# A change to a kernel

A Trainium2 kernel in Tile. Each change is traced through the code before it is run; then its result is given, and at the end why.

## The inputs

From the reference program:

~~~python
D_MODEL = 1024
BATCH = 1
SEQ = 512
DEPTH = 1
HEAD_DIM = 64
NSA_HEADS = 8
NSA_KV_GROUPS = 2
NSA_GROUP = NSA_HEADS // NSA_KV_GROUPS
NSA_WIDTH = NSA_HEADS * HEAD_DIM
NSA_KV_WIDTH = NSA_KV_GROUPS * HEAD_DIM
CMP_BLOCK = 32
CMP_STRIDE = 16
CMP_SPAN = CMP_BLOCK // CMP_STRIDE
CMP_HIDDEN = 256
SLC_BLOCK = 64
SLC_RATIO = SLC_BLOCK // CMP_STRIDE
SLC_TOPK = 16
OVERLAP_W = (1, 2, 2, 2, 1)
WINDOW = 512
WIN_QBLOCK = 128
REL_BUCKETS = 32
REL_MAX_DIST = 128
RWKV_HEADS = 8
RWKV_WIDTH = RWKV_HEADS * HEAD_DIM
LORA_W = 64
LORA_A = 64
LORA_G = 128
GN_EPS = 64e-5
D_FF = 2816
CONV_WIDTH = 3
RMS_EPS = 1e-6
NEG_INF = -1e30
FORCE = 1e9
RWKV_SIZES = (RWKV_WIDTH, RWKV_WIDTH, RWKV_WIDTH, LORA_W, LORA_A, LORA_G)
RWKV_IN_WIDTH = sum(RWKV_SIZES)
RWKV_SPLITS = tuple(np.cumsum(RWKV_SIZES)[:-1].tolist())
IN_WIDTH = sum(IN_SIZES)
IN_SPLITS = tuple(np.cumsum(IN_SIZES)[:-1].tolist())
kernel_name = 'hybrid_nsa_rwkv7_convffn'
~~~

The reference program's inputs, by name, type and shape:

~~~text
x: float32 [1, 512, 1024]
attn_norm_g: float32 [1, 1024]
w_in: float32 [1, 1024, 5144]
rel_bias: float32 [32, 8]
q_norm_g: float32 [1, 64]
k_norm_g: float32 [1, 64]
cmp_pe_k: float32 [1, 32, 64]
cmp_w1_k: float32 [1, 2048, 256]
cmp_w2_k: float32 [1, 256, 64]
cmp_pe_v: float32 [1, 32, 64]
cmp_w1_v: float32 [1, 2048, 256]
cmp_w2_v: float32 [1, 256, 64]
rwkv_mu: float32 [1, 1792]
rwkv_w0: float32 [1, 512]
rwkv_w2: float32 [1, 64, 512]
rwkv_a0: float32 [1, 512]
rwkv_a2: float32 [1, 64, 512]
rwkv_g2: float32 [1, 128, 512]
rwkv_k_k: float32 [1, 512]
rwkv_k_a: float32 [1, 512]
rwkv_r_k: float32 [1, 8, 64]
rwkv_ln_g: float32 [1, 512]
rwkv_ln_b: float32 [1, 512]
w_proj_a: float32 [1, 512, 1024]
w_proj_b: float32 [1, 512, 1024]
w_out: float32 [1, 1024, 1024]
ffn_norm_g: float32 [1, 1024]
w_up: float32 [1, 1024, 5632]
conv_w: float32 [1, 3, 5632]
conv_b: float32 [1, 5632]
w_down: float32 [1, 2816, 1024]
~~~

## The kernel

This version passes the check below. Parts that the changes do not touch are left out, as marked.

~~~python
import math
from contextlib import ExitStack
import numpy as np
import concourse.bass as bass
import concourse.tile as tile
from concourse import mybir
from concourse._compat import with_exitstack
F32 = mybir.dt.float32
F32R = mybir.dt.float32r
I32 = mybir.dt.int32
AF = mybir.ActivationFunctionType
ALU = mybir.AluOpType
AX = mybir.AxisListType
PSUM = bass.MemoryType.PSUM
DRAM = bass.MemoryType.DRAM
S = 512
D = 1024
NT = S // 128
KT = D // 128
DH = 64
H = 8
NH2 = H // 2
C = 64
NCH = S // C
DFF = 2816
NF = DFF // 128
NCMP = 31
NEG = -1e30
NGA = 1
NGB = 7
DECAY = math.exp(-0.5)
O_Q, O_KC, O_VC, O_KS, O_VS, O_KW, O_VW, O_GATE, O_RWKV, O_GA, O_GB = (
    0, 512, 640, 768, 896, 1024, 1152, 1280, 1304, 3096, 4120)
W_SW = O_RWKV - O_KS
ROWS = {}
# ... lines 36 to 41 left out
NROWS = _n
NR0 = ROWS["ffn_norm_g"][0]
DBG = {}
def consts_array():
    p = np.arange(128)
    q = np.arange(128)
    ident = np.eye(128)
    s, t = p[:, None] % C, q[None, :] % C
    mask = np.where(q[None, :] < C, s < t, s <= t)
    ones = (p[:, None] // DH) == (q[None, :] // DH)
    cmask = p[:, None] >= np.arange(32)[None, :] * 16 + 31
    return np.concatenate([ident, mask, ones, cmask], axis=1).astype(np.float32)
def onehot_array():
    def bucket(n):
        m = np.maximum(n, 1).astype(np.float32)
        ratio = np.log(m / np.float32(16)) / np.float32(math.log(8.0))
        large = np.minimum(16 + (ratio * np.float32(16)).astype(np.int32), 31)
        return np.where(n < 16, n, large)
    dist = 255 - np.arange(384)
    oh = np.zeros((33, dist.size), np.float32)
    ok = dist >= 0
    oh[bucket(np.maximum(dist, 0)), np.arange(dist.size)] = ok
    oh[32] = ~ok
    return oh
@with_exitstack
def hybrid_block(ctx: ExitStack, tc: tile.TileContext, A: dict, out: bass.AP):
    nc = tc.nc
    v, sc, te = nc.vector, nc.scalar, nc.tensor
    NWARM = 22
    def dbg(name, ap):
        if name in DBG:
            nc.sync.dma_start(DBG[name], ap)
    x_in = A["x"][0]
    w_in = A["w_in"][0]
    cp = ctx.enter_context(tc.tile_pool(name="const", bufs=1))
    ps = ctx.enter_context(tc.tile_pool(name="psum", bufs=1, space=PSUM))
    hp = ctx.enter_context(tc.tile_pool(name="hT", bufs=1))
    dp = ctx.enter_context(tc.tile_pool(name="dram", bufs=1, space=DRAM))
    wp = ctx.enter_context(tc.tile_pool(name="w", bufs=1))
    def pool(name, side="left"):
        cm = tc.tile_pool(name=name, bufs=1, side=side)
        return cm, cm.__enter__()
    def close(cm):
        cm.__exit__(None, None, None)
    def bank(tag, bufs, shape=(128, 512)):
        return ps.tile(list(shape), F32, name="ps_" + tag, tag=tag, bufs=bufs)
    def mmb():
        return bank("mm", 4)
    def pa():
        return bank("a", 2)
    def pb():
        return bank("b", 2)
    def mm(o, l, r, start, stop):
        te.matmul(o, lhsT=l, rhs=r, start=start, stop=stop)
    def act(o, i, f=AF.Copy, **kw):
        sc.activation(o, i, f, **kw)
    def tt(o, a, b, op):
        v.tensor_tensor(o, a, b, op=op)
    def ts(o, a, s1, s2, op0=ALU.mult, op1=ALU.add):
        if s2 is None:
            v.tensor_scalar(o, a, s1, None, op0=op0)
        else:
            v.tensor_scalar(o, a, s1, s2, op0=op0, op1=op1)
    def stt(o, a, s, b, op0=ALU.mult, op1=ALU.add):
        v.scalar_tensor_tensor(o, a, s, b, op0=op0, op1=op1)
    kc = cp.tile([128, 416], F32, name="kc")
    ident, mask, ones, cmask = kc[:, 0:128], kc[:, 128:256], kc[:, 256:384], kc[:, 384:416]
    prm = cp.tile([128, NROWS], F32, name="prm")
    cw = cp.tile([128, 4, 2 * NF], F32, name="cw")
    xp_cm, xp = pool("x")
    xt = xp.tile([128, NT, D], F32, name="xt")
    eps1 = xp.tile([128, 1], F32, name="eps1")
    v.memset(eps1, 1e-6)
    one = xp.tile([128, 1], F32, name="one")
    v.memset(one, 1.0)
    act(one, one, AF.Sqrt)
    pr0 = xp.tile([8, 128], F32, name="pr0")
# ... lines 119 to 122 left out
    pra = xp.tile([NR0, 128], F32, name="pra")
    for name in ("rwkv_mu", "rwkv_w0", "rwkv_a0", "rwkv_k_k", "rwkv_k_a", "rwkv_r_k", "rwkv_ln_g", "rwkv_ln_b"):
        r0, n = ROWS[name]
        src = A[name]
        if name == "rwkv_r_k":
            src = src.rearrange("l h d -> l (h d)")
        nc.gpsimd.dma_start(pra[r0:r0 + n], src[0].rearrange("(r p) -> r p", p=128))
    nc.gpsimd.dma_start(kc[:, 128:416], A["consts"][:, 128:416])
    ang = cp.tile([128, 8], F32, name="ang")
    pt = pa()
    te.transpose(pt[:, 0:8], pr0, ident[0:8, 0:8])
    v.tensor_copy(ang, pt[:, 0:8])
    def col(name, i=0):
        r0, n = ROWS[name]
        return prm[:, r0 + i:r0 + i + 1]
    def cols(name):
        r0, n = ROWS[name]
        return prm[:, r0:r0 + n]
    def rstd(ap, n, eps=1e-6, tag=""):
        p, w = ap.shape
        m, y = (cp.tile([128, 32], F32, name=k, tag=k + tag, bufs=2)[0:p, 0:w] for k in ("rs_m", "rs_y"))
        ts(m, ap, 1.0 / n, eps)
        ts(ap.bitcast(I32), m.bitcast(I32), -0.5, float(0x5f3759df))
        for i in range(3):
            tt(y, ap, ap, ALU.mult)
            stt(y, y, -0.5, m, ALU.mult, ALU.mult)
            stt(ap, y, 1.5, ap, ALU.add, ALU.mult)
    def square_sums(ss, h, xt, t, hf):
        cs = slice(512 * hf, 512 * hf + 512)
        act(h[:, cs], xt[:, t, cs], AF.Square, accum_out=ss[:, t, hf:hf + 1])
    def pair_transposes(gcols, hh, hl, hs, pair):
        cs = slice(256 * pair, 256 * pair + 256)
        pts = [pa(), pa(), pb(), pb()]
        def part(k):
            return pts[k % 4][:, 256 * (k // 4):256 * (k // 4) + 256]
        for j in range(4):
            for k in (j, j + 4):
                for i in range(2):
                    te.transpose(part(k)[:, 128 * i:128 * i + 128], hs[2 * pair + i][:, 128 * k:128 * k + 128], ident)
        for k in range(KT):
            act(hh[:, k, cs], part(k), AF.Copy, scale=gcols[:, k:k + 1])
            stt(hl[:, k, cs], part(k), gcols[:, k:k + 1], hh[:, k, cs].bitcast(F32), ALU.mult, ALU.subtract)
    def norm_tiles(pool_):
        return (cp.tile([128, NT, 2], F32, name="ss", tag="ss"),
                [pool_.tile([128, D], F32, name="h", tag="h", bufs=NT) for _ in range(NT)])
    hh = hp.tile([128, KT, S], F32R, name="hh", tag="hh")
    hl = hp.tile([128, KT, S], F32R, name="hl", tag="hl")
    def weight_tiles():
        def cols(w, o, kt=KT, eng=v):
            return w[:, o:o + 128], kt, 128, eng
        def rows(w, o, n, kt=KT, eng=v):
            step = 1024 // n
            for i, k0 in enumerate(range(0, kt, step)):
                kn = min(step, kt - k0)
                yield w[128 * k0:128 * (k0 + kn), o:o + n], kn, n, eng[i] if type(eng) is list else eng
# ... lines 178 to 184 left out
        yield from rows(w_in, O_Q, 512, eng=[v, pool_, ("spare", pool_), v])
        yield cols(w_in, O_VC)
        yield from rows(w_in, O_KS, 256, eng=[v, ("spare", v)])
        for m in range(NGA):
            yield cols(w_in, O_GA + 128 * m)
        yield from rows(w_in, O_KW, 280, eng=pool_)
        for m in range(NGA, KT):
            if m < 4:
                for s4 in range(m if m > NGA else 0, m + 1):
                    for s_ in "kv":
                        yield A["cmp_w1_" + s_][0][512 * s4:512 * s4 + 512], 4, 256, None
            yield cols(w_in, O_GA + 128 * m)
        for m in range(NGB):
# ... lines 198 to 213 left out
    def wload():
        nxt = next(wtiles, None)
        if nxt is not None:
            src, kt, n, eng = nxt
            raw = wp.tile([128, kt, n], F32, name="raw", tag="raw", bufs=3)
            nc.sync.dma_start(raw, src.rearrange("(k p) n -> p k n", p=128))
            loads.append((raw, kt, n, eng))
    def wsplit():
        if loads and urgent and loads[0][3] != ():
            with tc.high_priority():
                wsplit_()
        else:
            wsplit_()
    urgent = []
    def wsplit_():
        if loads:
            raw, kt, n, eng = loads.pop(0)
            if eng is None:
                ahead.append(raw)
                return
            if type(eng) is tuple:
                eng = eng[1]
                hi, lo = (spare[:, i].rearrange("p (k n) -> p k n", n=n) for i in range(2))
                act(hi, raw)
            else:
                hi = wp.tile([128, kt, n], F32R, name="whi", tag="whi", bufs=2)
# ... lines 240 to 243 left out
                lo = wp.tile([128, kt, n], F32R, name="wlo", tag="wlo", bufs=2)
            eng.tensor_tensor(lo, raw, hi.bitcast(F32), op=ALU.subtract)
            ahead.append((hi, lo))
    def wnext(kt, n):
        wload()
        if loads and loads[0][3] != ():
            wsplit()
        w = ahead.pop(0)
        assert list((w if type(w) is not tuple else w[0]).shape) == [128, kt, n]
        return w
    _, hs = norm_tiles(xp)
    ssx = xp.tile([128, NT], F32, name="ssx")
# ... lines 256 to 258 left out
    def rstd2(r):
        m, y, z = (xp.tile([128, 2], F32, name=k, tag=k, bufs=2) for k in ("rx_m", "rx_y", "rx_z"))
        act(y, r, AF.Sqrt, scale=1.0 / D, bias=eps1)
        ts(m, r, 1.0 / D, 1e-6)
        v.reciprocal(y, y)
        tt(z, y, y, ALU.mult)
        stt(z, z, -0.5, m, ALU.mult, ALU.mult)
        stt(r, z, 1.5, y, ALU.add, ALU.mult)
    def scaled(eng, t, c0=0, n=D):
        o, i, r = hs[t][:, c0:c0 + n], xt[:, t, c0:c0 + n], ssx[:, t:t + 1]
        if eng is sc:
            act(o, i, AF.Copy, scale=r)
        else:
            ts(o, i, r, None)
    with tc.manual_schedule(engines={getattr(mybir.EngineType, e) for e in ("PE", "Activation", "DVE", "Pool")}):
        warm = pb()
        for i in range(NWARM):
            te.transpose(warm[:, 0:128], ident, ident)
# ... lines 277 to 279 left out
        for t in (2, 3):
            act(hs[t], xt[:, t], AF.Square, accum_out=ssx[:, t:t + 1])
        pts = [mmb() if k < 4 else pa() if k < 6 else pb() for k in range(KT)]
        def turn(t, k):
            te.transpose(pts[k][:, 128 * t:128 * t + 128], hs[t][:, 128 * k:128 * k + 128], ident)
# ... lines 285 to 289 left out
        hi = wp.tile([128, KT, 128], F32R, name="whi", tag="whi", bufs=2)
        lo = wp.tile([128, KT, 128], F32R, name="wlo", tag="wlo", bufs=2)
# ... lines 292 to 301 left out
        for k in range(KT):
            turn(2, k)
            turn(3, k)
            act(hh[:, k], pts[k], AF.Copy, scale=ang[:, k:k + 1])
            stt(hl[:, k], pts[k], ang[:, k:k + 1], hh[:, k].bitcast(F32), ALU.mult, ALU.subtract)
        p0 = mmb()
        nlo = 0
        for k in range(KT):
            mm(p0, hi[:, k], hh[:, k], k == 0, False)
            mm(p0, hi[:, k], hl[:, k], False, False)
            for _ in range((0, 0, 1, 1, 2, 1, 1, 2)[k]):
                mm(p0, lo[:, nlo], hh[:, nlo], False, nlo == KT - 1)
                nlo += 1
            if k == 6:
                pt = pa()
                te.transpose(pt[:, 0:NR0], pra, ident[0:NR0, 0:NR0])
                v.tensor_copy(prm[:, 0:NR0], pt[:, 0:NR0])
        assert nlo == KT
    omm = cp.tile([128, 14], F32, name="omm")
    ts(omm, cols("rwkv_mu"), -1.0, 1.0)
    w0h = cp.tile([128, 4], F32, name="w0h")
    ts(w0h, cols("rwkv_w0"), 0.5, None)
    kah = cp.tile([128, 4], F32, name="kah")
    ts(kah, cols("rwkv_k_a"), 0.5, None)
    a0h = cp.tile([128, 4], F32, name="a0h")
    ts(a0h, cols("rwkv_a0"), 0.5, None)
    oma = cp.tile([128, 4], F32, name="oma")
    ts(oma, cols("rwkv_k_a"), -0.5, 1.0)
    dbg("hh", hh.bitcast(F32))
    dbg("hl", hl.bitcast(F32))
    close(xp_cm)
    def run(g):
        while True:
            try:
                next(g)
            except StopIteration as e:
                return e.value
    def dense_fm_g(xh, xl, kt=KT):
        hi, lo = wnext(kt, 128)
        p = mmb()
        for k in range(kt):
            mm(p, hi[:, k], xh[:, k], k == 0, False)
            mm(p, hi[:, k], xl[:, k], False, False)
            if 4 * k == 3 * kt - 4:
                yield
        for k in range(kt):
            mm(p, lo[:, k], xh[:, k], False, k == kt - 1)
        return p
    def dense_fm(xh, xl, kt=KT):
        return run(dense_fm_g(xh, xl, kt))
    gp_cm, gp = pool("tb", "right")
    ab_cm, abp = pool("ab", "right")
# ... lines 354 to 356 left out
    AR = mp.tile([128, NH2, NCH, 2, C], F32, name="AR", tag="AR")
    AB = abp.tile([128, NCH, NH2, 2, 128], F32, name="AB")
    BKT = rp.tile([128, NCH, NH2, 2, DH], F32, name="BKT")
    UV = rp.tile([128, NCH, NH2, 2, DH], F32, name="UV")
    BO = gp.tile([128, 4, S], F32, name="BO", tag="BO")
    PC = rp.tile([128, NH2, NCH], F32, name="PC")
    sg = gp.tile([128, S], F32, name="sg", tag="sg")
    g2 = gp.tile([128, 512], F32, name="g2", tag="g2")
    scanm = tp.tile([128, NCH, C], F32, name="scanm")
    v.memset(scanm, 1.0)
    v.memset(scanm[:, :, 0:1], 0.0)
    wa = tp.tile([128, 512], F32, name="wa")
    nc.gpsimd.dma_start(wa[0:64], A["rwkv_w2"][0])
    nc.gpsimd.dma_start(wa[64:128], A["rwkv_a2"][0])
    nc.gpsimd.dma_start(g2, A["rwkv_g2"][0])
    def shift_mix(p, m, dst):
        mu = col("rwkv_mu", m)
        act(dst, p, AF.Copy, scale=omm[:, m:m + 1])
        stt(dst[:, 1:], p[:, :-1], mu, dst[:, 1:])
    def t2(name, bufs=1):
        return tp.tile([128, S], F32, name=name, tag=name, bufs=bufs)
    xw = t2("xw")
    shift_mix(p0, 12, xw)
    act(xw[0:64], xw[0:64], AF.Tanh)
    shift_mix(dense_fm(hh, hl), 13, sg)
    act(sg, sg, AF.Tanh, scale=0.5)
    ts(sg, sg, 0.25, 0.25)
    prb = tp.tile([NROWS - NR0, 128], F32, name="prb")
    for name, (r0, n) in ROWS.items():
        if r0 >= NR0:
            r0 -= NR0
            src = A[name]
            if name.startswith("cmp_pe"):
                src = src.rearrange("l a d -> l (a d)")
            if n == 1:
                nc.gpsimd.dma_start(prb[r0:r0 + 1, 0:64], src)
                nc.gpsimd.dma_start(prb[r0:r0 + 1, 64:128], src)
            else:
                nc.gpsimd.dma_start(prb[r0:r0 + n], src[0].rearrange("(r p) -> r p", p=128))
    cr = tp.tile([88, 2, 128], F32, name="cr")
    nc.gpsimd.dma_start(cr[0:44, 0], A["conv_w"][0, 0].rearrange("(r p) -> r p", p=128))
    nc.gpsimd.dma_start(cr[44:88, 0], A["conv_w"][0, 1].rearrange("(r p) -> r p", p=128))
    nc.gpsimd.dma_start(cr[0:44, 1], A["conv_w"][0, 2].rearrange("(r p) -> r p", p=128))
    nc.gpsimd.dma_start(cr[44:88, 1], A["conv_b"][0].rearrange("(r p) -> r p", p=128))
    def chunks(ap):
        return ap.rearrange("p (c t) -> p c t", t=C)
    def late_params():
        pt = pa()
        te.transpose(pt[:, 0:NROWS - NR0], prb, ident[0:NROWS - NR0, 0:NROWS - NR0])
        v.tensor_copy(prm[:, NR0:NROWS], pt[:, 0:NROWS - NR0])
        ts(qg8, col("q_norm_g"), 0.125, None)
        pt = pa()
        te.transpose(pt[:, 0:88], cr[:, 0], ident[0:88, 0:88])
        te.transpose(pt[:, 88:176], cr[:, 1], ident[0:88, 0:88])
        v.tensor_copy(cw.rearrange("p a f -> p (a f)"), pt[:, 0:176])
    qg8 = cp.tile([128, 1], F32, name="qg8")
    L = {}
    def front(p):
        cs = slice(128 * p, 128 * p + 128)
        kx = t2("kx", 2)
        pk = dense_fm(hh, hl)
        zw, za = pa(), pb()
        mm(zw, wa[0:64, cs], xw[0:64], True, True)
        mm(za, wa[64:128, cs], xw[64:128], True, True)
        shift_mix(pk, 4 + p, kx)
        cl = t2("cl")
        act(cl, zw, AF.Tanh, scale=0.5, bias=w0h[:, p:p + 1])
        aa = t2("aa", 2)
        act(aa, za, AF.Tanh, scale=0.5, bias=a0h[:, p:p + 1])
        ts(cl, cl, -0.5 * DECAY, -0.5 * DECAY)
        cum = t2("cum")
        v.tensor_tensor_scan(out=cum, data0=scanm.rearrange("p c t -> p (c t)"), data1=cl, initial=0.0,
                             op0=ALU.mult, op1=ALU.add)
        ep = tp.tile([128, NCH, C + 1], F32, name="ep", tag="ep", bufs=2)
        v.memset(ep[:, :, 0:1], 1.0)
        act(ep[:, :, 1:], chunks(cum), AF.Exp)
        pi = t2("pi", 2)
        act(pi, cum, AF.Exp, scale=-1.0)
        v.tensor_copy(PC[:, p, :, None], ep[:, :, C:C + 1])
        L[p] = dict(kx=kx, aa=aa, ep=ep, pi=pi)
    def norms(p):
        kx = L[p]["kx"]
        kk = t2("kk", 2)
        act(kk, kx, AF.Square, scale=col("rwkv_k_k", p))
        ss = pa()
        mm(ss, ones, kk, True, True)
        rn = t2("rn", 2)
        ts(rn, ss, 1e-24, None, op0=ALU.max)
        act(rn, rn, AF.Ln)
        act(rn, rn, AF.Exp, scale=-0.5)
        L[p].update(kk=kk, rn=rn)
    def receptance(p):
        rx = t2("rx", 2)
        shift_mix(dense_fm(hh, hl), p, rx)
        L[p]["rx"] = rx
    def values_of(p):
        vx = t2("vx")
        shift_mix(dense_fm(hh, hl), 8 + p, vx)
        L[p]["vx"] = vx
    def values_tok(p):
        vx = L[p]["vx"]
        pt = pb()
        for i in range(4):
            te.transpose(pt[:, 128 * i:128 * i + 128], vx[:, 128 * i:128 * i + 128], ident)
        for r in range(2):
            for cc in range(2):
                act(UV[64 - 64 * r:128 - 64 * r, cc::2, p, r, :],
                    pt[64 * cc:64 * cc + 64].rearrange("p (c r d) -> p c r d", r=2, d=DH)[:, :, r, :])
    def vectors(p):
        kx, aa, ep, pi, kk, rn, rx, vx = (L[p][k] for k in ("kx", "aa", "ep", "pi", "kk", "rn", "rx", "vx"))
        stt(AR[:, p, :, 1, :], chunks(rx), 1.0, ep[:, :, 1:], ALU.mult, ALU.mult)
        stt(kk, kx, col("rwkv_k_k", p), rn, ALU.mult, ALU.mult)
        stt(AR[:, p, :, 0, :], chunks(kk), -1.0, ep[:, :, 0:C], ALU.mult, ALU.mult)
        stt(kk, aa, 1.0, kk, ALU.add, ALU.mult)
        bh = tp.tile([128, NCH, 3, C], F32, name="bh", tag="bh")
        stt(bh[:, :, 0, :], chunks(kk), 0.5, chunks(pi), ALU.mult, ALU.mult)
        v.tensor_copy(bh[64:128, :, 2, :], bh[64:128, :, 0, :])
        ts(aa, aa, kah[:, p:p + 1], oma[:, p:p + 1])
        stt(kx, kx, 1.0, aa, ALU.mult, ALU.mult)
        stt(bh[:, :, 1, :], chunks(kx), 1.0, chunks(pi), ALU.mult, ALU.mult)
        tv = t2("tv")
        stt(tv, rx, col("rwkv_r_k", p), kx, ALU.mult, ALU.mult)
        L[p]["bh"] = bh
        bs = pa()
        mm(bs, ones, tv, True, True)
        tt(BO[:, p], bs, vx, ALU.mult)
    def gram(p):
        bh = L[p]["bh"]
        ptr = [pb(), pa()]
        for c in range(NCH):
            for r in range(2):
                rs = slice(64 * r, 64 * r + 64)
                te.transpose(ptr[r][:, 64 * c:64 * c + 64], bh[rs, c, r:r + 2].rearrange("p a t -> p (a t)"),
                             ident[rs, rs])
        for r in range(2):
            act(BKT[:, :, p, r, :], ptr[r].rearrange("p (c j) -> p c j", c=NCH))
        for c0 in range(0, NCH, 4):
            ptr = [mmb(), mmb()] if c0 else [pb(), pa()]
            for i in range(4):
                for r in range(2):
                    rs = slice(64 * r, 64 * r + 64)
                    mm(ptr[r][:, 128 * i:128 * i + 128], bh[rs, c0 + i, r:r + 2].rearrange("p a t -> p (a t)"),
                       AR[rs, p, c0 + i].rearrange("p a t -> p (a t)"), True, True)
            for r in range(2):
                tt(AB[:, c0:c0 + 4, p, r, :], ptr[r].rearrange("p (c t) -> p c t", c=4),
                   mask[:, None, :].to_broadcast([128, 4, 128]), ALU.mult)
    front(0)
    norms(0)
    receptance(0)
    values_of(0)
    late_params()
    for p in range(NH2):
        if p + 1 < NH2:
            front(p + 1)
            norms(p + 1)
        values_tok(p)
        vectors(p)
        if p + 1 < NH2:
            receptance(p + 1)
        gram(p)
        if p + 1 < NH2:
            values_of(p + 1)
        if p + 2 == NH2:
            kcp = dense_fm(hh, hl)
    dbg("AR", AR)
    dbg("BO", BO)
    close(tp_cm)
    m2_cm, m2 = pool("mix2")
    sg_cm, sgp = pool("sig")
    spare = sgp.tile([128, 2, 1024], F32R, name="spare", tag="sg0")
    sg1 = sgp.tile([128, 4, S], F32, name="sg1", tag="sg1")
    tp_cm, tp = pool("rinv")
    ABq = [AB.rearrange("p c a r t -> p (c a) r t")[:, :, g, :] for g in range(2)]
    inv = tp.tile([128, 2, 32, 32], F32, name="inv", tag="inv")
    Nn, Tn = inv[:, 0], inv[:, 1]
    nc.gpsimd.memset(Tn, 0.0)
    nc.gpsimd.memset(Tn.rearrange("p t s -> p (t s)")[:, 0:1024:33], 1.0)
    for g in range(2):
        for b in range(2):
            r = 64 * g + 32 * b
            v.transpose(Nn[r:r + 32].rearrange("p t s -> p t s"),
                        ABq[g][r:r + 32, :, 32 * b:32 * b + 32].rearrange("p q t -> p t q"))
    for k in range(31):
        m, n = 31 - k, k + 1
        tm = tp.tile([128, 256], F32, name="Tm", tag="Tm")
        tmv = tm[:, 0:m * n].rearrange("p (t s) -> p t s", s=n)
        stt(tmv, Nn[:, k + 1:, k:k + 1].to_broadcast([128, m, n]), 1.0,
            Tn[:, k:k + 1, 0:n].to_broadcast([128, m, n]), ALU.mult, ALU.mult)
        stt(Tn[:, k + 1:, 0:n], tmv, 1.0, Tn[:, k + 1:, 0:n], ALU.mult, ALU.add)
    def dense_tok_g(n, xh, xl, kt=KT):
        banks = [mmb() for _ in range(NT)]
        step = 1024 // n
        tiles = [list(range(k0, min(k0 + step, kt))) for k0 in range(0, kt, step)]
        def passes(parts, ts_):
            for part in range(2):
                for ks, w in parts:
                    for i, k in enumerate(ks):
                        for t in ts_:
                            qs = slice(128 * t, 128 * t + 128)
                            if part == 0:
                                mm(banks[t][:, 0:n], xh[:, k, qs], w[0][:, i], k == 0, False)
                                mm(banks[t][:, 0:n], xl[:, k, qs], w[0][:, i], False, False)
                            else:
                                mm(banks[t][:, 0:n], xh[:, k, qs], w[1][:, i], False, k == kt - 1)
                    if len(ts_) > 1:
                        yield
# ... lines 563 to 565 left out
        for t in range(NT):
            yield from passes(last, [t])
            if t < NT - 1:
                yield
        return banks
    def dense_tok(*a, **kw):
        return run(dense_tok_g(*a, **kw))
    QK = m2.tile([128, 4096], F32, name="QK", tag="QK")
    qn = QK[:, 0:2048].rearrange("p (t c) -> p t c", t=NT)
    kn = QK[:, 2048:3072].rearrange("p (t b c) -> p t b c", t=NT, b=2)
    Dc = QK[:, 3072:4096].rearrange("p (a g t) -> p a g t", a=2, g=2)
    vt = m2.tile([128, NT, 2, 128], F32, name="vt")
    gts = m2.tile([128, NT, 24], F32, name="gts")
    qss = m2.tile([128, NT, 8], F32, name="qss")
    kss = m2.tile([128, 2, NT, 2], F32, name="kss")
    KC = m2.tile([128, 2, 2, 32], F32R, name="KC")
    def heads(ap):
        return ap.rearrange("p (h d) -> p h d", d=DH)
    def windows(a, p):
        for g in range(2):
            for r in range(2):
                act(Dc[64 * r:64 * r + 64, a, g, :], p[64 * g:64 * g + 64, r::2])
    windows(0, kcp)
    urgent.append(1)
    bq = dense_tok(512, hh, hl)
    for t in range(NT):
        act(qn[:, t], bq[t])
        for h in range(H):
            act(QK[:, 2048 + 64 * h:2112 + 64 * h], bq[t][:, 64 * h:64 * h + 64], AF.Square,
                accum_out=qss[:, t, h:h + 1])
    windows(1, dense_fm(hh, hl))
    oh, rbx, vb = QK[0:33, 2048:2432], QK[0:33, 2440:2448], QK[0:8, 2560:2944]
    nc.gpsimd.memset(rbx[32:33], NEG)
    sc.dma_start(rbx[0:32], A["rel_bias"])
    sc.dma_start(oh, A["onehot"])
    pt = pa()
    mm(pt[0:8, 0:384], rbx, oh, True, True)
    act(vb, pt[0:8, 0:384])
    vd = dp.tile([8, 16 * 385], F32, name="vd")
    sc.dma_start(vd.rearrange("h (i m) -> h i m", m=385)[:, :, 0:384], vb[:, None, :].to_broadcast([8, 16, 384]))
    def kv_proj(b, n):
        bkv = yield from dense_tok_g(n, hh, hl)
        for t in range(NT):
            act(kn[:, t, b], bkv[t][:, 0:128])
            for g in range(2):
                act(bkv[t][:, 384:448], bkv[t][:, 64 * g:64 * g + 64], AF.Square, accum_out=kss[:, b, t, g:g + 1])
            act(vt[:, t, b], bkv[t][:, 128:256])
            if b == 1:
                act(gts[:, t], bkv[t][:, 256:280], AF.Tanh, scale=0.5)
        if b == 1:
            norm_keys(1)
    def norm_keys(b):
        rstd(kss[:, b].rearrange("p t h -> p (t h)"), DH)
        for t in range(NT):
            nc.gpsimd.tensor_tensor(heads(kn[:, t, b]), heads(kn[:, t, b]),
                                    kss[:, b, t, :, None].to_broadcast([128, 2, DH]), op=ALU.mult)
    run(kv_proj(0, 256))
    sg0 = sgp.tile([128, 4, S], F32, name="sg0", tag="sg0")
# ... lines 624 to 632 left out
    def half(g, b):
        return slice(64 * g + 32 * b, 64 * g + 32 * b + 32)
    def below(q0):
        ptr = [pa(), pb()]
        for i in range(16):
            for g in range(2):
                mm(ptr[g][half(g, 1), 32 * i:32 * i + 32], ABq[g][half(g, 0), q0 + i, 32:64], Y1[half(g, 0), q0 + i],
                   True, True)
        for g in range(2):
            act(Y1[half(g, 1), q0:q0 + 16].rearrange("p q s -> p (q s)"), ptr[g][half(g, 1)])
    def left(q0):
        ptr = [pa(), pb()]
        for i in range(16):
            for g in range(2):
                mm(ptr[g][half(g, 0), 32 * i:32 * i + 32], Y1[half(g, 1), q0 + i], ABq[g][half(g, 1), q0 + i, 32:64],
                   True, True)
        for g in range(2):
            act(ABq[g][half(g, 0), q0:q0 + 16, 32:64], ptr[g][half(g, 0)].rearrange("p (q t) -> p q t", t=32))
    fill = kv_proj(1, 280)
    urgent.clear()
    with tc.manual_schedule(engines={mybir.EngineType.PE, mybir.EngineType.Pool}):
        for m in range(NGA):
            act(siga[m], dense_fm(hh, hl))
        below(0)
        below(16)
# ... lines 658 to 673 left out
    def compress():
        Rk = [sg1[:, 2 * a:2 * a + 2].rearrange("p m s -> p (m s)").rearrange("p (j g n) -> p j g n", j=16, g=2)
              for a in range(2)]
        for a, s_ in enumerate("kv"):
            v.memset(Rk[a][:, :, :, 31:32], 0.0)
            r0 = ROWS["cmp_pe_" + s_][0]
            for g in range(2):
                dv = Dc[:, a, g].rearrange("p (n j) -> p j n", j=8)
# ... lines 682 to 688 left out
        kcs = cp.tile([32, 2], F32, name="kcs")
        yield
        hx = mmb()[:, 0:256]
        for s4 in range(4):
# ... lines 693 to 697 left out
            if s4 == 1:
                for a, s_ in enumerate("kv"):
                    nc.sync.dma_start(cw2[:, a], A["cmp_w2_" + s_][0].rearrange("(m p) d -> p m d", p=128))
            yield
        act(hid, hx, AF.Square)
        ts(hid, hid, 0.044715, 1.0)
        tt(hid, hid, hx, ALU.mult)
        act(hid, hid, AF.Tanh, scale=math.sqrt(2.0 / math.pi))
        stt(hid, hid, 1.0, hx, ALU.add, ALU.mult)
        yield
# ... lines 708 to 717 left out
        for g in range(2):
            for e in range(2):
                bs = slice(64 * g + 32 * e, 64 * g + 32 * e + 32)
                for m in range(2):
                    mm(kc_ps[bs, 128:192], hidT[:, m, 1, 32 * g:32 * g + 32], cw2[:, 1, m], m == 0, m == 1)
        for g in range(2):
            for e in range(2):
                bs = slice(64 * g + 32 * e, 64 * g + 32 * e + 32)
                act(vcb[bs, 2 * g + e], kc_ps[bs, 128:192], AF.Copy, scale=0.5)
        for g in range(2):
            act(kcd[:, g, 0], kc_ps[0:32, 64 * g:64 * g + 64], AF.Copy, scale=0.5)
            act(kcd[:, g, 1], kcd[:, g, 0], AF.Square, accum_out=kcs[:, g:g + 1])
        rstd(kcs, DH)
        for g in range(2):
            ts(kcd[:, g, 1], kcd[:, g, 0], kcs[:, g:g + 1], None)
            ts(kcd[:, g, 0], kcd[:, g, 0], kcs[:, g:g + 1], None)
        yield
        pt = mmb()
        for g in range(2):
            te.transpose(pt[:, 32 * g:32 * g + 32], kcd[:, g].rearrange("p a d -> p (a d)"), ident[0:32, 0:32])
        ptv = pt[:, 0:64].rearrange("p (g n) -> p g n", g=2)
        act(KC[:, :, 0], ptv, AF.Copy, scale=kg)
        stt(KC[:, :, 1], ptv, kg, KC[:, :, 0].bitcast(F32), ALU.mult, ALU.subtract)
    def group_norm(c0, Ys):
        n1 = tp.tile([128, H], F32, name="n1", tag="n1", bufs=2)
        bc = n1[:, :, None].to_broadcast([128, H, DH])
        v.tensor_reduce(n1, Ys, axis=AX.X, op=ALU.add)
        ts(n1, n1, -1.0 / DH, None)
        tt(Ys, Ys, bc, ALU.add)
        sq = tp.tile([128, H, DH], F32, name="sq", tag="o", bufs=2)
# ... lines 748 to 751 left out
        yield
        qs = slice(C * c0, C * c0 + 128)
        pt = pa()
        gg = pb()
        o = tp.tile([128, NH2, 128], F32, name="o", tag="o", bufs=2)
        for p in range(NH2):
            ps_ = slice(128 * p, 128 * p + 128)
            te.transpose(pt[:, ps_], Ys[:, 2 * p:2 * p + 2].rearrange("p h d -> p (h d)"), ident)
            mm(gg[:, ps_], g2[:, ps_], sg[:, qs], True, True)
        for p in range(NH2):
            act(o[:, p], pt[:, 128 * p:128 * p + 128], AF.Identity, scale=col("rwkv_ln_g", p),
                bias=col("rwkv_ln_b", p))
        tt(o, o, BO[:, :, qs], ALU.add)
        tt(BO[:, :, qs], o, gg.rearrange("p (a t) -> p a t", a=NH2), ALU.mult)
    def fill_chain():
        cp_ = compress()
# ... lines 768 to 771 left out
        yield from kv1
        ts(gts, gts, 0.25, 0.25)
        yield
        for m in range(NGA, KT):
            next(cp_, None)
            act(siga[m], (yield from dense_fm_g(hh, hl)))
            yield
        assert next(cp_, 0) == 0
        for m in range(NGB):
            act(tb[m], (yield from dense_fm_g(hh, hl)))
            yield
    ABf = AB.rearrange("p c a r t -> p (c a r t)")
    BT = ABf[:, 0:H * S].rearrange("p (h n) -> p h n", h=H)
    tb = [ABf[:, S * (H + m):S * (H + m) + S] for m in range(KT)]
    BC = cp.tile([128, 2, 2, 2, 56], F32, name="BC")
    def bias_rows(a):
        o = 127 - 16 * a
        nc.sync.dma_start(BT[16 * a:16 * a + 16, :, 256:512],
                          vd[:, 0:16 * 384].rearrange("h (i m) -> i h m", m=384)[:, :, o:o + 256])
    def bias_compressed():
        nc.gpsimd.memset(BC.rearrange("p j g e n -> p (j g e) n")[:, :, 31:56], NEG)
        for j in range(2):
            src = BT.rearrange("p (g j e) n -> p j g e n", g=2, j=2)[:, j]
            v.tensor_copy(BC[:, j, :, :, 0:15], src[:, :, :, 256:257].to_broadcast([128, 2, 2, 15]))
            v.tensor_copy(BC[:, j, :, :, 15:31], src[:, :, :, 271:512:16])
    fill = fill_chain()
    def hsl(r, n=64):
        return slice(64 * r, 64 * r + n)
    def x_own(c, X):
        for p in range(NH2):
            for r in range(2):
                o = hsl(1 - r)
                mm(X[hsl(r), 64 * p:64 * p + 64], AB[o, c, p, r, 0:64], UV[o, c, p, r, :], p == 0,
                   c == 0 and p == NH2 - 1)
    with tc.manual_schedule(engines={mybir.EngineType.PE}):
        M0 = Ys = gn = None
        X = pb()
        x_own(0, X)
        next(fill, None)
        for c in range(NCH):
            Y = pa()
# ... lines 813 to 820 left out
            Xs = tp.tile([128, NH2, DH], F32, name="Xs", tag="Xs", bufs=2)
            v.tensor_copy(Xs, X[:, 0:256].rearrange("p (a d) -> p a d", d=DH))
            next(fill, None)
            U = pb()
            for p in range(NH2):
                for r in range(2):
                    mm(U[hsl(r), 64 * p:64 * p + 64], AB[hsl(r), c, p, r, 0:64], Xs[hsl(r), p], True, True)
            act(UV[0:64, c, :, 0, :], U[0:64, 0:256].rearrange("p (a d) -> p a d", d=DH))
            v.tensor_copy(UV[64:128, c, :, 1, :], U[64:128, 0:256].rearrange("p (a d) -> p a d", d=DH))
            if c < NCH - 1:
                X = pb()
                x_own(c + 1, X)
            next(fill, None)
            if c < NCH - 1:
                Mp = pa()
                for p in range(NH2):
                    for r in range(2):
                        mm(Mp[hsl(r), 64 * p:64 * p + 64], BKT[:, c, p, r, :], UV[:, c, p, r, :], True, True)
                M1 = tp.tile([128, NH2, DH], F32, name="M", tag="M", bufs=2)
                mpv = Mp[:, 0:256].rearrange("p (a d) -> p a d", d=DH)
# ... lines 841 to 850 left out
            if c % 2 == 0:
                Ys = tp.tile([128, H, DH], F32, name="Ys", tag="Ys", bufs=2)
# ... lines 853 to 873 left out
    qst = qk.tile([128, H, S], F32R, name="qst")
    KH = qk.tile([128, 2, 2, S], F32R, name="KH")
    KL = qk.tile([128, 2, 2, S], F32R, name="KL")
    def queries(p):
        pt = pa()
        for t in range(NT):
            te.transpose(pt[:, 128 * t:128 * t + 128], qn[:, t, 128 * p:128 * p + 128], ident)
        for r in range(2):
            i, o = slice(64 * r, 64 * r + 64), slice(64 - 64 * r, 128 - 64 * r)
            act(qst[i, 2 * p + r], pt[i], AF.Copy, scale=qg8[i])
            stt(qst[o, 2 * p + r], pt[i], qg8[i], qst[i, 2 * p + r].bitcast(F32), ALU.mult, ALU.subtract)
    def keys(b):
        pt = pb()
        for t in range(NT):
            te.transpose(pt[:, 128 * t:128 * t + 128], kn[:, t, b], ident)
        for g in range(2):
            i = slice(64 * g, 64 * g + 64)
            act(KH[i, b, g], pt[i], AF.Copy, scale=kg[i])
            stt(KL[i, b, g], pt[i], kg[i], KH[i, b, g].bitcast(F32), ALU.mult, ALU.subtract)
        for g in range(2):
            i, o = slice(64 * g, 64 * g + 64), slice(64 - 64 * g, 128 - 64 * g)
            nc.gpsimd.dma_start(KH[o, b, g], KH[i, b, g])
            nc.gpsimd.dma_start(KL[o, b, g], KL[i, b, g])
    def ob_parts(t):
        qs = slice(128 * t, 128 * t + 128)
        act(obT[:, 0, :, qs], BO[:, :, qs])
        tt(obT[:, 1, :, qs], BO[:, :, qs], obT[:, 0, :, qs].bitcast(F32), ALU.subtract)
    KTS = {mybir.EngineType.PE}
    with tc.manual_schedule(engines=KTS):
        obT = mp.tile([128, 2, NH2, S], F32R, name="obT", tag="AR")
# ... lines 904 to 922 left out
    sC2 = gp.tile([128, 512], F32, name="sC2", tag="sg").rearrange("p (a h n) -> p a h n", a=2, n=32)
    at_cm, at = pool("att")
    Ob, db, tb3 = mmb(), [mmb(), mmb()], mmb()
    nd = [0]
    def dense_steps(xh, xl, kt):
# ... lines 928 to 935 left out
        for k in range(kt):
            mm(p, lo[:, k], xh[:, k], False, k == kt - 1)
            if k < kt - 1:
                yield
        return p
    def fillers():
        for m in range(KT):
            act(siga[m], siga[m], AF.Tanh, scale=0.5)
            if m + NGB < KT:
                act(tb[m + NGB], (yield from dense_steps(hh, hl, KT)))
                yield
            act(tb[m], tb[m], AF.Tanh, scale=0.5)
            stt(tb[m], tb[m], 1.0, (yield from dense_steps(obT[:, 0], obT[:, 1], NH2)), ALU.add, ALU.mult)
            yield
    fill = fillers()
    def filler(n):
        for _ in range(n):
            next(fill, None)
    oaT = m2.tile([128, 2, NH2, S], F32R, name="oaT", tag="QK")
    ev, tn = [0], [0]
    Ps, PTk = {}, {}
    PTs = hp.tile([128, 8, S], F32, name="PTs", tag="hh")
    Pb = [at.tile([128, 4 * S], F32, name="P0"), gp.tile([128, 4 * S], F32, name="P1", tag="BO")]
    P23 = hp.tile([128, 2, 4 * S], F32, name="P23", tag="hl")
    Pb += [P23[:, 0], P23[:, 1]]
    def evac(pt):
        PT = PTs[:, ev[0] % 8]
        if ev[0] % 2 == 0:
            act(PT, pt)
        else:
            v.tensor_copy(PT, pt)
        ev[0] += 1
        return PT
    def compressed(qt):
        qs = slice(128 * qt, 128 * qt + 128)
        pc = pa().rearrange("p (j g e a n) -> p j g e a n", j=2, g=2, e=2, a=2)
        for h in range(H):
            g, j, e = h // 4, h // 2 % 2, h % 2
            mm(pc[:, j, g, e], qst[:, h, qs], KC[:, g], True, True)
        sC = sC2[:, qt % 2]
        mx = at.tile([128, H], F32, name="mx", tag="mx", bufs=2)
        pcs = pc.rearrange("p j g e a n -> p (j g e) a n")
        tt(sC, pcs[:, :, 0], BC.rearrange("p j g e n -> p (j g e) n")[:, :, 24 - 8 * qt:56 - 8 * qt], ALU.add)
        tt(sC, sC, pcs[:, :, 1], ALU.add)
        v.tensor_reduce(mx, sC, axis=AX.X, op=ALU.max)
        tt(sC, sC, mx[:, :, None].to_broadcast([128, H, 32]), ALU.subtract)
        act(sC, sC, AF.Exp)
        if qt == 0:
            tt(sC, sC, cmask[:, None, :].to_broadcast([128, H, 32]), ALU.mult)
        v.tensor_reduce(mx, sC, axis=AX.X, op=ALU.add)
        ts(mx, mx, 1e-30, None, op0=ALU.max)
        v.reciprocal(mx, mx)
        mxv = mx.rearrange("p (j g e) -> p j g e", j=2, g=2)
        tt(mxv, mxv, gts[:, qt].rearrange("p (g j e x) -> p j g e x", g=2, j=2, e=2)[:, :, :, :, 0], ALU.mult)
        tt(sC, sC, mx[:, :, None].to_broadcast([128, H, 32]), ALU.mult)
    def compressed_t(qt):
        sC = sC2[:, qt % 2]
        pt = pa()
        for j in range(2):
            te.transpose(pt[:, 128 * j:128 * j + 128], sC[:, 4 * j:4 * j + 4].rearrange("p h n -> p (h n)"), ident)
        act(sC.rearrange("p h n -> p (h n)"), pt[:, 0:256])
    def scores(u, n):
        qt, g, bs = u
        qs = slice(128 * qt, 128 * qt + 128)
        N = 128 * (qt + 1)
        R = 4 * len(bs)
        P = Pb[units.index(u) % 4][:, 0:R * N].rearrange("p (r n) -> p r n", n=N)
        nm = at.tile([128, 8], F32, name="nm", tag="nm", bufs=2)
        sm = at.tile([128, 8], F32, name="sm", tag="sm", bufs=2)
        per = 4 // (qt + 1)
        nb = R // per
        for i0 in range(0, R, per):
            sp = pa()
            for i in range(i0, i0 + per):
                h, b = 4 * g + i % 4, bs[i // 4]
                o = sp[:, N * (i - i0):N * (i - i0) + N]
                mm(o, qst[:, h, qs], KH[:, b, g, 0:N], True, False)
                mm(o, qst[:, h, qs], KL[:, b, g, 0:N], False, True)
            for i in range(i0, i0 + per):
                h = 4 * g + i % 4
                v.tensor_tensor_reduce(out=P[:, i], in0=sp[:, N * (i - i0):N * (i - i0) + N], in1=BT[:, h, 384 - 128 * qt:512],
                                       scale=-1.0, scalar=-NEG, op0=ALU.add, op1=ALU.min, accum_out=nm[:, i:i + 1])
                act(P[:, i], P[:, i], AF.Exp, scale=-1.0, bias=nm[:, i:i + 1], accum_out=sm[:, i:i + 1])
            ib = i0 // per
            filler(n * (ib + 1) // nb - n * ib // nb)
        v.reciprocal(sm[:, 0:R], sm[:, 0:R])
        for x, b in enumerate(bs):
            tt(sm[:, 4 * x:4 * x + 4], sm[:, 4 * x:4 * x + 4], gts[:, qt, 12 * g + 1 + b:12 * g + 12:3], ALU.mult)
        for i in range(R):
            if i % 4 == 3:
                act(P[:, i], P[:, i], AF.Copy, scale=sm[:, i:i + 1])
            else:
                ts(P[:, i], P[:, i], sm[:, i:i + 1], None)
        Ps[u] = P
    def turns(u):
        qt, g, bs = u
        P = Ps.pop(u)
        PTk[u] = []
        for x in range(len(bs)):
            for k in range(qt + 1):
                pt = tb3 if tn[0] % 3 == 2 else pb()
                tn[0] += 1
                for i in range(4):
                    te.transpose(pt[:, 128 * i:128 * i + 128], P[:, 4 * x + i, 128 * k:128 * k + 128], ident)
                PTk[u].append((bs[x], k, evac(pt)))
    def values(u):
        qt, g, bs = u
        qs = slice(128 * qt, 128 * qt + 128)
        O = Ob[:, 256 * g:256 * g + 256]
        if bs[0] == 0:
            sCT = sC2[:, qt % 2].rearrange("p h n -> p (h n)")
            for j in range(2):
# ... lines 1048 to 1050 left out
        for b, k, PT in PTk.pop(u):
            for r in range(2):
                mm(O[64 * r:64 * r + 64].rearrange("p (a q) -> p a q", a=2), vt[:, k, b, 64 * g:64 * g + 64],
                   PT.rearrange("p (h q) -> p h q", h=4)[:, r::2, :], False, b == 1 and k == qt)
        if bs[-1] == 1:
            ov = O.rearrange("p (a q) -> p a q", a=2)
            act(oaT[:, 0, 2 * g:2 * g + 2, qs], ov)
# ... lines 1058 to 1081 left out
    mpad = me.tile([128, 48], F32, name="mpad")
    v.memset(mpad, 0.0)
    mTl = me.tile([128, KT, S], F32R, name="mTl")
    mTh = mp.tile([128, KT, S], F32R, name="mTh", tag="AR")
    for m in range(KT):
        cs = slice(128 * m, 128 * m + 128)
        pA = dense_fm(oaT[:, 0], oaT[:, 1], 4)
        ta = me.tile([128, S], F32, name="ta", tag="ta", bufs=2)
        stt(ta, siga[m], 1.0, pA, ALU.add, ALU.mult)
# ... lines 1091 to 1096 left out
    x1 = xr.tile([128, NT, D], F32, name="x1")
    sc.dma_start(x1, x_in.rearrange("(t p) d -> p t d", p=128))
    nt_cm, ntp = pool("nt")
    ss, hs = norm_tiles(ntp)
    Wh = hp.tile([128, KT, 512], F32R, name="Wh", tag="hh")
    Wl = hp.tile([128, KT, 512], F32R, name="Wl", tag="hl")
    hh = xr.tile([128, KT, S], F32R, name="hh2")
    hl = xr.tile([128, KT, S], F32R, name="hl2")
    xpad = xr.tile([128, 32], F32, name="xpad")
    v.memset(xpad, 0.0)
    ssr = ntp.tile([128, NT], F32, name="ssr")
    gn2 = cols("ffn_norm_g")
    def add(t, hf, bank_):
        cs = slice(512 * hf, 512 * hf + 512)
        tt(x1[:, t, cs], x1[:, t, cs], bank_, ALU.add)
        square_sums(ss, hs[t], x1, t, hf)
    def norm2(pair):
        t = 2 * pair
        r = ssr[:, t:t + 2]
        tt(r, ss[:, t:t + 2, 0], ss[:, t:t + 2, 1], ALU.add)
        rstd(r, D)
        act(hs[t], x1[:, t], AF.Copy, scale=r[:, 0:1])
        ts(hs[t + 1], x1[:, t + 1], r[:, 1:2], None)
    bo = dense_tok(512, mTh, mTl)
# ... lines 1121 to 1146 left out
        tiles = [ahead.pop(0) for _ in range(2)]
# ... lines 1148 to 1166 left out
    cgv = hp.tile([128, 4, S], F32, name="cgv", tag="hh")
    aT = fp.tile([128, 2, NF, S], F32R, name="aT")
    def conv(p, f, i):
        c = cgv[:, i]
        act(c, p, AF.Identity, scale=cw[:, 2, f:f + 1], bias=cw[:, 3, f:f + 1])
        stt(c[:, 1:], p[:, :-1], cw[:, 1, f:f + 1], c[:, 1:])
        stt(c[:, 2:], p[:, :-2], cw[:, 0, f:f + 1], c[:, 2:])
        return c
# ... lines 1175 to 1192 left out
_INS = ['x', 'attn_norm_g', 'w_in', 'rel_bias', 'q_norm_g', 'k_norm_g', 'cmp_pe_k', 'cmp_w1_k', 'cmp_w2_k',
# ... lines 1194 to 1196 left out
def kernel(**inputs):
# ... lines 1198 to 1204 left out
    for n, a in given.items():
        arrays[f"in_{n}_dram"] = a
        aps[n] = nc.dram_tensor(f"in_{n}_dram", a.shape, mybir.dt.from_np(a.dtype), kind="ExternalInput").ap()
    o = nc.dram_tensor("out_0_dram", (1, S, D), F32, kind="ExternalOutput").ap()
# ... lines 1209 to 1213 left out
~~~

## The check

Each version is built for the chip and then run in the instruction-level simulator with its race detector on. The run must end, and the outputs must be finite and agree with the reference within bounds. A version can fail by a data race, a semaphore race, a deadlock, NaN or inf, wrong values, a read of memory that it has not written, or a refusal by the build. The simulator fills memory that was never written with NaN and refuses most reads of bytes that still belong to an earlier tile. Tile gives a tile its slot at its first write; tiles of one tag take their slots in the order in which the code first writes them, while other ready work may be reordered; a deadlock over slots is found when the kernel is built. The race detector takes semaphore waits and drains, with what follows from them, as order. Queue order serves between TensorE's matmuls and transposes, except in the row-tile case below; on another engine it does not order a compute instruction's write after an earlier compute instruction's read, whatever the distance. It also counts as data races, when nothing orders them, two engines on one PSUM bank and 32-partition quadrant, reads included; two matmuls from different row tiles of one tiling mode into one bank and quadrant; and two Pool instructions in which different Q7 cores both read or both write the same 16 partitions, the cores being counted from each operand's start partition. A wait on an engine's compute instruction covers its earlier compute instructions. Most reads of SBUF or PSUM bytes last written under another tensor's name are refused, padding included.

## Change 1, to the kernel above

~~~diff
--- before.py
+++ after.py
@@ -411,14 +411,15 @@
         v.tensor_copy(cw.rearrange("p a f -> p (a f)"), pt[:, 0:176])
     qg8 = cp.tile([128, 1], F32, name="qg8")
     L = {}
-    def front(p):
+    def keys_of(p):
+        kx = t2("kx", 2)
+        shift_mix(dense_fm(hh, hl), 4 + p, kx)
+        L[p] = dict(kx=kx)
+    def decays(p):
         cs = slice(128 * p, 128 * p + 128)
-        kx = t2("kx", 2)
-        pk = dense_fm(hh, hl)
         zw, za = pa(), pb()
         mm(zw, wa[0:64, cs], xw[0:64], True, True)
         mm(za, wa[64:128, cs], xw[64:128], True, True)
-        shift_mix(pk, 4 + p, kx)
         cl = t2("cl")
         act(cl, zw, AF.Tanh, scale=0.5, bias=w0h[:, p:p + 1])
         aa = t2("aa", 2)
@@ -433,17 +434,27 @@
         pi = t2("pi", 2)
         act(pi, cum, AF.Exp, scale=-1.0)
         v.tensor_copy(PC[:, p, :, None], ep[:, :, C:C + 1])
-        L[p] = dict(kx=kx, aa=aa, ep=ep, pi=pi)
+        L[p].update(aa=aa, ep=ep, pi=pi)
+    def head_sums(src):
+        o = pa()
+        for i in range(2):
+            for r in range(2):
+                a, b = slice(64 * r, 64 * r + 64), slice(64 * (r ^ i), 64 * (r ^ i) + 64)
+                cs = slice(256 * i, 256 * i + 256)
+                mm(o[b, cs], ones[a, a], src[a, cs], True, True)
+        return o
+    EXCH = [(slice(0, 128), slice(0, 128), slice(0, 256)), (slice(0, 64), slice(64, 128), slice(256, 512)),
+            (slice(64, 128), slice(0, 64), slice(256, 512))]
     def norms(p):
         kx = L[p]["kx"]
         kk = t2("kk", 2)
         act(kk, kx, AF.Square, scale=col("rwkv_k_k", p))
-        ss = pa()
-        mm(ss, ones, kk, True, True)
+        ss = head_sums(kk)
         rn = t2("rn", 2)
-        ts(rn, ss, 1e-24, None, op0=ALU.max)
-        act(rn, rn, AF.Ln)
-        act(rn, rn, AF.Exp, scale=-0.5)
+        ts(kk, ss, 1e-24, None, op0=ALU.max)
+        act(kk, kk, AF.Ln)
+        for d, s_, cs in EXCH:
+            act(rn[d, cs], kk[s_, cs], AF.Exp, scale=-0.5)
         L[p].update(kk=kk, rn=rn)
     def receptance(p):
         rx = t2("rx", 2)
@@ -476,10 +487,11 @@
         stt(bh[:, :, 1, :], chunks(kx), 1.0, chunks(pi), ALU.mult, ALU.mult)
         tv = t2("tv")
         stt(tv, rx, col("rwkv_r_k", p), kx, ALU.mult, ALU.mult)
-        L[p]["bh"] = bh
-        bs = pa()
-        mm(bs, ones, tv, True, True)
-        tt(BO[:, p], bs, vx, ALU.mult)
+        L[p].update(bh=bh, tv=tv)
+    def bonus(p):
+        bs = head_sums(L[p]["tv"])
+        for d, s_, cs in EXCH:
+            tt(BO[d, p, cs], bs[s_, cs], L[p]["vx"][d, cs], ALU.mult)
     def gram(p):
         bh = L[p]["bh"]
         ptr = [pb(), pa()]
@@ -500,20 +512,24 @@
             for r in range(2):
                 tt(AB[:, c0:c0 + 4, p, r, :], ptr[r].rearrange("p (c t) -> p c t", c=4),
                    mask[:, None, :].to_broadcast([128, 4, 128]), ALU.mult)
-    front(0)
+    keys_of(0)
+    decays(0)
     norms(0)
     receptance(0)
     values_of(0)
     late_params()
     for p in range(NH2):
         if p + 1 < NH2:
-            front(p + 1)
-            norms(p + 1)
+            keys_of(p + 1)
         values_tok(p)
         vectors(p)
         if p + 1 < NH2:
             receptance(p + 1)
         gram(p)
+        bonus(p)
+        if p + 1 < NH2:
+            norms(p + 1)
+            decays(p + 1)
         if p + 1 < NH2:
             values_of(p + 1)
         if p + 2 == NH2:
~~~

### Trace

1. Hunks, in order.
- Hunk 1: `front` splits into `keys_of` (tile `kx`, bufs 2, one "mm" bank) and `decays` (`zw` on tag "a", `za` on tag "b").
- Hunk 2: `L[p].update`; new `head_sums`, four matmuls with 64-row operands into one `pa()` tile; table `EXCH`; `norms` writes max and Ln into `kk`, Exp into `rn` in three pieces.
- Hunk 3: `tv` is stored; new `bonus` writes `BO[d, p, cs]` in three `tt` from `bs` and `vx`.
- Hunk 4: new call order; `norms(p + 1)` and `decays(p + 1)` follow `gram(p)` and `bonus(p)`.

2. `head_sums` by hand. `o` is [128, 512] fp32, 2 KiB per partition, one bank.
- i=0, r=0: a=0:64, b=0:64, columns 0:256.
- i=0, r=1: a=64:128, b=64:128, columns 0:256.
- i=1, r=0: a=0:64, b=64:128 (0^1=1), columns 256:512.
- i=1, r=1: a=64:128, b=0:64 (1^1=0), columns 256:512.

The row tile follows the start partition of `lhsT` and `rhs`, the column tile that of the output. M1 is row 0 into quadrants 0-1, M2 row 64 into quadrants 2-3, M3 row 0 into quadrants 2-3, M4 row 64 into quadrants 0-1. All four have K=64, M=64, so they share one tiling mode.

3. Operands and values. `ones[a, a]` and `src[a, cs]` both start at partition 64r, a legal position; N=256 fits a bank. `ones` is `(p // DH) == (q // DH)`, so `ones[a, a]` is all ones and each output row holds the sum over head r's 64 channels. Does a later `start=True` spoil an earlier result? It clears bits only, and each matmul is a whole group (`True, True`) on its own partitions and columns. The four pieces cover all 128 × 512 elements, so `ts(kk, ss, ...)` reads nothing unwritten.

4. `EXCH`. In columns 256:512, head 0's sums lie in partitions 64:128 (M3) and head 1's in 0:64 (M4). Entry 2 writes d=0:64 from s_=64:128, which gives head 0's sums to head 0's rows. Entry 3 is the mirror. Entry 1 passes columns 0:256 straight through. `rn` is fully written with the right values. `kk` now holds logarithms, and `vectors` overwrites it whole in `stt(kk, kx, col("rwkv_k_k", p), rn, ...)` before `kk` is read again.

5. Do two row tiles write one bank and quadrant without order? M2 (row 64) and M3 (row 0) are neighbours on TensorE and both write quadrants 2-3 of `o`, at columns 0:256 and 256:512. M1 (row 0) and M4 (row 64) both write quadrants 0-1. The Trainium skill, "PSUM — Partial Sum Buffer", states that different row tiles may not access one bank at the same time, that software must synchronise them, and that a different address in the same bank and quadrant still collides. Disjoint columns therefore do not help. The check counts this pair as a data race and says queue order does not serve across row tiles.

6. What could order them? Tile gives two TensorE instructions on one tile queue order only. M2 and M3 both write one bank of one tile, so they get that queue order and no wait. A semaphore wait in front of M3 or M4 would help only if it followed from the completion of M2 or M1. The waits available are these: `src` comes from the single `act(kk, kx, AF.Square, ...)`, which M1 already waits on; `ones` comes from the early `nc.gpsimd.dma_start(kc[:, 128:416], ...)`; the slot wait for `o` falls on M1. The reader `ts(kk, ss, ...)` comes after all four. Nothing in the printed lines makes M3 wait on M2 or M4 on M1.

Other ready matmuls may be scheduled between them, but they add queue distance, not a wait that follows from M2. In `gram`, by contrast, `ptr = [pb(), pa()]` gives each row tile r its own tile and so its own bank. `x_own` writes `X[hsl(r), ...]` from rows `hsl(1 - r)`, which keeps each quadrant pair with one row tile. `head_sums` does neither. The conflict stands, first in `norms(0)`, and again in every `norms` and `bonus`, eight calls in all.

7. Could the build refuse earlier? New operands, one at a time.
- `act(rn[d, cs], kk[s_, cs], AF.Exp, ...)`: SBUF input at partition 64, output at 0, 64 partitions, one tensor input. Both operands take their partitions from dim 0 with quadrant-aligned starts; `windows` uses the same 64-partition shift on ScalarE. The Trainium skill does not say more on a shift from SBUF to SBUF.
- `tt(BO[d, p, cs], bs[s_, cs], vx[d, cs], ...)`: one PSUM input, which is the limit for VectorE, and one SBUF input. The Trainium skill, "VectorE: DVE Perf Modes", says the back end compares the start partitions of SBUF inputs; only `vx` is one, so there is no pair to differ. The hang condition also needs two SBUF inputs.

No printed rule refuses these. No tile is added, so space is unchanged.

8. Slots under the new order. Does a one-slot tag wait on a reader that depends on it?
- `kx`, bufs 2: `keys_of(p + 1)` takes the slot of kx(p-1), last read in `vectors(p - 1)`, earlier in the code.
- `tv`, bufs 1: written in `vectors(p)`, read in `bonus(p)`; tv(p+1) is written in the next trip.
- `vx`, bufs 1: read in `values_tok(p)` and `bonus(p)`; `values_of(p + 1)` follows `bonus(p)`.
- `kk`, `rn`, `aa`, `ep`, `pi`, bufs 2: written at the end of trip p, read in `vectors(p + 1)`.
- Tag "a", 2 slots, trip 0: `gram` ptr[1] twice, `bs`, `ss`, `zw`. Each is read within its own function from inputs written earlier in the code.
- Tag "mm", 4 slots: each `dense_fm` bank is consumed by `shift_mix` at once; `gram` holds two.
- Trip 3: only `values_tok`, `vectors`, `gram`, `bonus`; `kcp` holds one "mm" slot from trip 2, leaving three for the two that `gram` takes.

Every wait points backwards in the code, so no cycle forms.

9. Dictionary and weights. `L[p] = dict(kx=kx)` creates the entry before each `update`; `vectors(p + 1)` finds all eight keys. The `dense_fm` order is k0, r0, v0, then k, r, v for each p+1, then `kcp`, the same as before. The matching lines of `weight_tiles` are left out, and the sequence of `wnext` calls is unchanged. `zw` and `za` come from different row tiles but lie on tags "a" and "b", two banks.

10. Weighing. Values, coverage and slots close in steps 3, 4, 8 and 9. A refusal of the partition-shifted operands of step 7 is possible but rests on no printed rule. The conflict of steps 5 and 6 holds on every schedule that adds no wait between M2 and M3 or between M1 and M4, and the code supplies none. The forecast is a data race on a bank of tag "a", between matmuls of rows 0:64 and 64:128, first met in `head_sums(kk)` of `norms(0)`.

Verdict before the run: it fails with a data race (chance of passing: 9 in 100).

### Result

The version failed with a data race.

~~~text
PsumBankConflict: PSUM bank conflict (core 0): PE WRITE(ps_a_410) and the earlier PE WRITE(ps_a_410) both use PSUM bank 1, partitions 64-95, and nothing orders them: the earlier instruction is PE instruction #139 and engine PE is only synchronized with PE instructions through #130. PSUM collision: two Tensor Engine matmuls from different row tiles (stationary operands at SBUF partitions 64 and 0, tiling mode 64x64) write the same PSUM bank quadrant (partitions 64-127 and 64-127) without ordering. The PE array runs different row tiles of one tiling mode concurrently; on trn2 this is NRT error 1004 (PSUM_COLLISION) at 4 or more fp32 columns per matmul and silently wrong sums at 1-2 columns.
Prior Instruction I-412 :  PE Matmult out=[dt.float32@ps_a_410_set+32768:[[512, 64], [1, 256]]] in=[dt.float32@kk_408_set+32768:[[512, 64], [1, 256]], dt.float32@kc_69_set+26944:[[416, 64], [1, 64]]] start_tensor_calc=True stop_tensor_calc=True tile_size=(64, 64) tile_position=(64, 64) 
Current Instruction I-413 :  PE Matmult out=[dt.float32@ps_a_410_set+33024:[[512, 64], [1, 256]]] in=[dt.float32@kk_408_set+256:[[512, 64], [1, 256]], dt.float32@kc_69_set+256:[[416, 64], [1, 64]]] start_tensor_calc=True stop_tensor_calc=True tile_size=(64, 64) tile_position=(0, 64) 
~~~

## Trying a fix

Steps 5 and 6 found it: I-412 at tile_position (64, 64) and I-413 at (0, 64) are M2 and M3, both writing partitions 64-127 of ps_a_410 in bank 1. The repair gives each i its own bank, so row tiles meet in no quadrant.

~~~diff
--- before.py
+++ after.py
@@ -437,10 +437,10 @@
         L[p].update(aa=aa, ep=ep, pi=pi)
     def head_sums(src):
-        o = pa()
+        o = [pa(), pb()]
         for i in range(2):
             for r in range(2):
                 a, b = slice(64 * r, 64 * r + 64), slice(64 * (r ^ i), 64 * (r ^ i) + 64)
                 cs = slice(256 * i, 256 * i + 256)
-                mm(o[b, cs], ones[a, a], src[a, cs], True, True)
+                mm(o[i][b, cs], ones[a, a], src[a, cs], True, True)
         return o
     EXCH = [(slice(0, 128), slice(0, 128), slice(0, 256)), (slice(0, 64), slice(64, 128), slice(256, 512)),
@@ -452,5 +452,7 @@
         ss = head_sums(kk)
         rn = t2("rn", 2)
-        ts(kk, ss, 1e-24, None, op0=ALU.max)
+        for i in range(2):
+            cs = slice(256 * i, 256 * i + 256)
+            ts(kk[:, cs], ss[i][:, cs], 1e-24, None, op0=ALU.max)
         act(kk, kk, AF.Ln)
         for d, s_, cs in EXCH:
@@ -492,5 +494,5 @@
         bs = head_sums(L[p]["tv"])
         for d, s_, cs in EXCH:
-            tt(BO[d, p, cs], bs[s_, cs], L[p]["vx"][d, cs], ALU.mult)
+            tt(BO[d, p, cs], bs[cs.start // 256][s_, cs], L[p]["vx"][d, cs], ALU.mult)
     def gram(p):
         bh = L[p]["bh"]
~~~

M1 and M2 share the tag "a" bank in separate quadrant pairs; M3 and M4 do so on tag "b". All four 64-row matmuls remain, and both readers select the bank by columns. Each call now takes one "b" slot of two, released by its own readers, so every slot wait still points backwards. SBUF space is unchanged. A fault that the first one hid, perhaps in the shifted pieces or the new order, is the remaining risk and looks small. Chance of passing: 89 in 100.

The patched version passed the check.

The passing run confirms the separation by bank and shows no second fault in its schedule; the patched version was not run on a chip. The patch cures the fault and keeps all four 64-row matmuls. It gives up one slot of tag "b" in each `head_sums` call, which may have to wait for that slot's earlier readers. Giving each row tile `r` its own bank, as `gram` does, would also serve.

## Why change 1 failed

The Trainium skill, "PSUM — Partial Sum Buffer", gives the rule: matmuls from different row tiles of one tiling mode may not write one bank and quadrant at the same time, whatever the columns.

Before the change, `mm(ss, ones, kk, True, True)` and `mm(bs, ones, tv, True, True)` each filled their bank with one 128-row matmul, so there was no second row tile.

A chip would be harmed: at 256 fp32 columns that page gives error 1004 if the two overlap.

The trace in hindsight. Steps 2, 5 and 6 decided it and hold. The pair M1 and M4 was not reported, since the run stopped first; the patch separates it as well. The doubt of step 7 is settled for the build and the simulator: the partition-shifted `act` and `tt` stand in the patched version, which passed. That version keeps the call order, which supports step 8; its count of slots had to be extended to tag "b". Step 9 rests partly on the left-out lines of `weight_tiles`, and the pass supports it.

To carry over. When a full-height matmul is split into matmuls of fewer rows, list row tile, bank and quadrants for each. Two different row tiles of one tiling mode must not write the same bank and quadrant without a wait or an explicit drain that orders them, even at disjoint columns.
